# A change to a kernel

A Trainium2 kernel in raw Bass. Each change is traced through the code before it is run; then its result is given, and at the end why.

## The inputs

From the reference program:

~~~python
D_MODEL = 1024
BATCH = 1
SEQ = 512
DEPTH = 1
DEC_BATCH = 8
DEC_SEQ = 4
PAST_LEN = 2048
PAGE_SIZE = 128
N_HEADS = 8
HEAD_DIM = 64
D_ATTN = N_HEADS * HEAD_DIM
MOBA_BLOCK = 256
MOBA_TOPK = 3
Q_BLOCK = 128
N_GROUPS = 8
D_SGU = 512
GROUP_DIM = D_SGU // N_GROUPS
CHUNK = 128
N_BUCKETS = 32
MAX_DISTANCE = 128
EPS = 1e-6
LN_EPS = 1e-5
SPLIT_POINTS = (D_ATTN, 2 * D_ATTN, 3 * D_ATTN, 4 * D_ATTN, 4 * D_ATTN + D_SGU, 4 * D_ATTN + 2 * D_SGU, 4 * D_ATTN + 3 * D_SGU, 4 * D_ATTN + 3 * D_SGU + D_MODEL)
D_IN_PROJ = 4 * D_ATTN + 3 * D_SGU + 2 * D_MODEL
kernel_name = 'hybrid_moba_gmlp_decode_step'
_drawn_inputs = setup_inputs
def setup_inputs(seed: int = 0) -> dict:
    key = jax.random.key(seed)
    ks = jax.random.split(key, 18)
    n_pages = PAST_LEN // PAGE_SIZE
    n_used = DEC_BATCH * n_pages
    n_phys = (5 * n_used) // 4
    nrm = jax.random.normal
    f32 = jnp.float32
    x_prompt = nrm(ks[0], (BATCH, SEQ, D_MODEL), f32)
    x_sample = nrm(ks[1], (DEC_BATCH, DEC_SEQ, D_MODEL), f32)
    cache_k = nrm(ks[2], (DEPTH, n_phys, PAGE_SIZE, N_HEADS, HEAD_DIM), f32)
    cache_v = nrm(ks[3], (DEPTH, n_phys, PAGE_SIZE, N_HEADS, HEAD_DIM), f32)
    page_table = jax.random.permutation(ks[4], n_phys)[:n_used].reshape(DEC_BATCH, n_pages).astype(jnp.int32)
    rel_bias = 0.5 * nrm(ks[5], (N_BUCKETS, N_HEADS), f32)
    norm_g = 1.0 + 0.1 * nrm(ks[6], (DEPTH, D_MODEL), f32)
    w_in = nrm(ks[7], (DEPTH, D_MODEL, D_IN_PROJ), f32) * D_MODEL ** -0.5
    sgu_ln_g = 1.0 + 0.1 * nrm(ks[8], (DEPTH, D_SGU), f32)
    sgu_ln_b = 0.02 * nrm(ks[9], (DEPTH, D_SGU), f32)
    w_s = nrm(ks[10], (DEPTH, N_GROUPS, CHUNK, CHUNK), f32) * CHUNK ** -0.5
    b_s = 1.0 + 0.1 * nrm(ks[11], (DEPTH, N_GROUPS, CHUNK), f32)
    w_pa = nrm(ks[12], (DEPTH, D_ATTN, D_MODEL), f32) * D_ATTN ** -0.5
    w_pb = nrm(ks[13], (DEPTH, D_SGU, D_MODEL), f32) * D_SGU ** -0.5
    w_o = nrm(ks[14], (DEPTH, D_MODEL, D_MODEL), f32) * D_MODEL ** -0.5
    final_norm_g = 1.0 + 0.1 * nrm(ks[15], (D_MODEL,), f32)
    return {'x_prompt': x_prompt, 'x_sample': x_sample, 'cache_k': cache_k, 'cache_v': cache_v,
            'page_table': page_table, 'rel_bias': rel_bias, 'norm_g': norm_g, 'w_in': w_in,
            'sgu_ln_g': sgu_ln_g, 'sgu_ln_b': sgu_ln_b, 'w_s': w_s, 'b_s': b_s,
            'w_pa': w_pa, 'w_pb': w_pb, 'w_o': w_o, 'final_norm_g': final_norm_g}
def setup_inputs(seed=0):
    import zlib
    import numpy as np
    out = dict(_drawn_inputs(seed))
    spreads = {}
    factors = {'cache_k': 3.185, 'cache_v': 2.94, 'sgu_ln_b': 2.893, 'b_s': 2.74}
    for name, (base, spread) in spreads.items():
        noise = np.random.default_rng([zlib.crc32(name.encode()), seed]).standard_normal(out[name].shape)
        drawn = base * np.exp(spread * noise) if base else spread * noise
        out[name] = jnp.asarray(drawn.astype(out[name].dtype))
    for name, factor in factors.items():
        out[name] = (out[name] * factor).astype(out[name].dtype)
    return out
~~~

## The kernel

This version passes the check below. Parts that the changes do not touch are left out, as marked.

~~~python
import math
from contextlib import ExitStack
import numpy as np
import concourse.bass as bass
from concourse import mybir
F32 = mybir.dt.float32
F32R = mybir.dt.float32r
I32 = mybir.dt.int32
ALU = mybir.AluOpType
ACT = mybir.ActivationFunctionType
AX = mybir.AxisListType
P = 128
DM = 1024
SEQ = 512
NB = 8
TD = 4
NSR = NB * TD
ROWS = SEQ + NSR
HALF = ROWS // 2
KC = DM // P
NH = 8
HD = 64
DA = NH * HD
PAIRS = DA // P
PAST = 2048
PG = 128
NPG = PAST // PG
# ... lines 28 to 32 left out
LN_EPS = 1e-5
UNIT = 8.0
NEG = -1e30
N_IN = 44
N_QKV = 12
PER = 4
N_MIX = 8
N_OUT = 8
N_TILES = N_IN + N_MIX + N_OUT
GA, GU, GV, GB, GMA, GMB = 0, 4, 8, 12, 16, 24
# ... lines 43 to 56 left out
C_ID, C_OSEL, C_TRI = 0, 128, 160
# ... lines 58 to 60 left out
T_TRIL, T_REP, T_DIAG = 0, 128, 160
T_COLS = 192
GATE_STEPS = ([(kind, g0 + x) for g0 in (GV, GU) for kind in ("square", "gelu") for x in (0, 2)]
# ... lines 64 to 90 left out
def build(nc, x_p, x_s, cache_k, cache_v, page_table, rel_bias, norm_g, w_in, ln_g, ln_b, w_s, b_s, w_pa, w_pb,
          w_o, fin_g, cst, ini, sgc, y_p, y_s, k_p, v_p, k_s, v_s, sgu_s):
    with ExitStack() as ctx:
        base = (nc.sbuf_base + 31) // 32 * 32
        top = [base]
        def at(name, shape, dt, offset):
            t = nc.alloc_sbuf_tensor_at(name, shape, dt, offset=offset)
            return t
# ... lines 99 to 105 left out
        def sem(name):
            return ctx.enter_context(nc.semaphore(name))
        x_at = mark()
        XH = sb("XH", [P, KC, ROWS], F32R)
        XL = sb("XL", [P, KC, ROWS], F32R)
        WRAW = sb("WRAW", [P, 2, KC, 2 * P])
        WH = sb("WH", [P, 2, KC, P], F32R)
        WL = sb("WL", [P, 2, KC, P], F32R)
        kv_at = mark()
        KRAW = sb("KRAW", [P, 2, 4, DA])
        VRAW = sb("VRAW", [P, 2, 2, DA])
        KTH = sb("KTH", [P, 2, DA], F32R)
        KTL = sb("KTL", [P, 2, DA], F32R)
        VH = sb("VH", [P, 2, DA], F32R)
        VL = sb("VL", [P, 2, DA], F32R)
        g_at = mark()
        G = sb("G", [P, 32, ROWS])
        CST = sb("CST", [P, C_COLS])
# ... lines 124 to 133 left out
        AO = at("AO", [P, SEQ], F32, top[0] - 4 * DA)[64:128, :]
# ... lines 135 to 151 left out
        GATE = sb("GATE", [32, 8])
# ... lines 153 to 164 left out
        MS = sb("MS", [P, 8])
        RSTD = sb("RSTD", [P, 8])
        NHALF = sb("NHALF", [P, 1])
# ... lines 168 to 171 left out
        XR = at("XR", [P, 5, DM], F32, o); o += 5 * DM * 4
        GBC = at("GBC", [P, DM], F32, o); o += DM * 4
        JUNK = at("JUNK", [P, DM], F32, o); o += DM * 4
        TS = at("TS", [P, 4, ROWS], F32, o); o += 4 * ROWS * 4
        RS = at("RS", [P, 4, 4, P], F32, o); o += 4 * 4 * P * 4
        RSS = at("RSS", [NSR, 4, P], F32, o); o += 4 * P * 4
        INI = at("INI", [NBUCK, I_COLS], F32, o); o += I_COLS * 4
        TAB = at("TAB", [NBUCK, NH], F32, o); o += NH * 4
        TB = at("TB", [NBUCK, TD, 32], F32, o); o += TD * 32 * 4
        VEC = at("VEC", [NH, VLEN], F32, o); o += VLEN * 4
        assert o <= g_at + 32 * ROWS * 4
# ... lines 183 to 201 stand in the diff
        o = g_at + 8 * ROWS * 4
        FX = at("FX", [P, 5, DM], F32, o); o += 5 * DM * 4
        FG = at("FG", [P, DM], F32, o); o += DM * 4
        FJ = at("FJ", [P, DM], F32, o); o += DM * 4
        assert o <= g_at + 32 * ROWS * 4
        BK = [ctx.enter_context(nc.psum_tensor(f"BK{i}", [P, 512], F32)) for i in range(8)]
        KTP = [BK[2], BK[3]]
        SCB = [BK[4], BK[5]]
        PTP = BK[6][:].rearrange("p (g x) -> p g x", g=NPG)
        OUT = BK[7][0:64, :]
        OTP = BK[7][:, 0:32].rearrange("p (c x) -> p c x", c=PAIRS)
        LOC = BK[7][0:32, 64:96]
        PTLP = BK[7][0:32, 96:128]
        IDN = CST[:, C_ID:C_ID + P]
# ... lines 216 to 219 left out
        attn_d = nc.dram_tensor("attn_scratch", [NH, HD, SEQ], F32, kind="Internal").ap()
        skew_d = nc.dram_tensor("skew_scratch", [P, NH, P + VLEN], F32, kind="Internal").ap()
        x_ld = [sem(f"x_ld{r}") for r in range(5)]
        cst_ld, ini_ld, pt_ld, gbc_ld = sem("cst_ld"), sem("ini_ld"), sem("pt_ld"), sem("gbc_ld")
        w_ld = [sem("w_ld0"), sem("w_ld1")]
        k_ld = [sem("k_ld0"), sem("k_ld1")]
        v_ld = [sem("v_ld0"), sem("v_ld1")]
        ss_ok, ms_ok, rstd_ok, xn_ok = sem("ss_ok"), sem("ms_ok"), sem("rstd_ok"), sem("xn_ok")
        xt_pe, xt_hi, xt_lo = sem("xt_pe"), sem("xt_hi"), sem("xt_lo")
        tb_ok, tab_pe, tab_ok, vec_st = sem("tb_ok"), sem("tab_pe"), sem("tab_ok"), sem("vec_st")
        w_hi, w_lo, pj, pj_ev = sem("w_hi"), sem("w_lo"), sem("pj"), sem("pj_ev")
        rows_pe, rs_ev, smp_ok = sem("rows_pe"), sem("rs_ev"), sem("smp_ok")
        ts_st = [sem(f"ts_st{i}") for i in range(4)]
        rs_st = [sem(f"rs_st{i}") for i in range(4)]
        kt_pe, kth, ktl, qk_pe = sem("kt_pe"), sem("kth"), sem("ktl"), sem("qk_pe")
        vh, vl, pv_pe = sem("vh"), sem("vl"), sem("pv_pe")
        qc_ok, loc_pe, sc_ok, eb_ok, ex_ok = sem("qc_ok"), sem("loc_pe"), sem("sc_ok"), sem("eb_ok"), sem("ex_ok")
        ptt_pe, pth_ok, ptl_ok = sem("ptt_pe"), sem("pth_ok"), sem("ptl_ok")
        ots_ok, ot_ev = sem("ots_ok"), sem("ot_ev")
        dchain, pchain, zero_ok = sem("dchain"), sem("pchain"), sem("zero_ok")
        at_ld, qk_ld, av_ld, tp_ld, sgw_ld, ln_ld, bs_ld = (sem(n) for n in ("at_ld", "qk_ld", "av_ld", "tp_ld", "sgw_ld", "ln_ld", "bs_ld"))
        stg_hi, stg_lo = sem("stg_hi"), sem("stg_lo")
        aq_pe, am_ok, ae_ok, ap_ok, at_pe, ath_ok, atl_ok, av_pe, ao_ok = (sem(n) for n in (
            "aq_pe", "am_ok", "ae_ok", "ap_ok", "at_pe", "ath_ok", "atl_ok", "av_pe", "ao_ok"))
        ao_st = sem("ao_st")
        el_act, el_dve, m_ok, y_ok = sem("el_act"), sem("el_dve"), sem("m_ok"), sem("y_ok")
# ... lines 246 to 252 stand in the diff
            if not isinstance(v, int) or v > 0:
                eng.wait_ge(s, v)
        def w_need(m):
# ... lines 256 to 269 stand in the diff
                    sp.dma_start(WRAW[:, slot], w_o[0, :, c:c + 2 * P].rearrange("(k p) n -> p k n", p=P)).then_inc(w_ld[slot], 16)
            else:
                sp.dma_start(WRAW[:, slot], w_in[0, :, bass.ds(m * 2 * P, 2 * P)].rearrange("(k p) n -> p k n", p=P)).then_inc(w_ld[slot], 16)
        @block.sync
        def _(sp):
            for r in range(5):
                if r < 4:
                    sp.dma_start(XR[:, r, :], x_p[0, r * P:(r + 1) * P, :]).then_inc(x_ld[r], 16)
                else:
                    sp.dma_start(XR[0:NSR, r, :], x_s.rearrange("b t d -> (b t) d")).then_inc(x_ld[r], 16)
                if r == 0:
                    sp.dma_start(GBC[:], bass.AP(norm_g.tensor, norm_g.offset, [[0, P], [1, DM]])).then_inc(gbc_ld, 16)
# ... lines 282 to 293 left out
            def load_k(b, q):
                wait(sp, kt_pe, 16 * b + 4 * (q - 1))
                sp.load(k_regs, PTB[0:1, bass.ds(NPG * b + 4 * q, 4)])
                for j in range(4):
                    page = sp.snap(k_regs[j], min_val=0, max_val=cache_k.shape[1] - 1)
                    sp.dma_start(KRAW[:, q % 2, j, :], cache_k[0, bass.ds(page, 1)].rearrange("a p h d -> (a p) (h d)")).then_inc(k_ld[q % 2], 16)
            def load_v(b, q):
                sp.load(v_regs, PTB[0:1, bass.ds(NPG * b + 4 * q, 4)])
                for j in range(4):
                    if j % 2 == 0:
                        wait(sp, vl, 16 * b + 2 * (2 * q + j // 2 - 1))
                    page = sp.snap(v_regs[j], min_val=0, max_val=cache_v.shape[1] - 1)
                    sp.dma_start(VRAW[:, j // 2, j % 2, :], cache_v[0, bass.ds(page, 1)].rearrange("a p h d -> (a p) (h d)")).then_inc(v_ld[j // 2], 16)
            def store_head(a):
                sp.wait_ge(ao_ok, 4 * a + 4)
                sp.dma_start(attn_d[bass.ds(a, 1)].rearrange("a p n -> (a p) n"), AO).then_inc(ao_st, 16)
            def load_head(a):
                wait(sp, aq_pe, 4 * a)
                for x, src in enumerate((q_d, k_d)):
                    sp.dma_start(QKR[:, x, :], src[bass.ds(a, 1)].rearrange("a p n -> (a p) n")).then_inc(qk_ld, 16)
                wait(sp, am_ok, 4 * a)
                sp.dma_start(TPH[:], skew_d[:, bass.ds(a, 1), P - 1:P - 1 + 2 * P].rearrange("p a n -> p (a n)")).then_inc(tp_ld, 16)
                wait(sp, av_pe, 4 * a)
                sp.dma_start(AVR[:], v_p[0, 0].rearrange("(r p) h d -> p r h d", p=P)[:, :, bass.ds(a, 1), :].rearrange("p r a d -> p r (a d)")).then_inc(av_ld, 16)
            def sample(b, pv):
# ... lines 319 to 329 left out
                load_v(b, 0)
                if pv:
                    store_head(b - 1)
# ... lines 333 to 335 left out
                        sp.wait_ge(rs_st[i], 32 * 2)
                    sp.wait_ge(vec_st, 16)
                load_head(b)
            load_k(0, 0)
            sample(0, False)
            sample(1, True)
# ... lines 342 to 361 stand in the diff
                sp.dma_start(FX[:, r, :], x_p[0, r * P:(r + 1) * P, :]).then_inc(fx_ld, 16)
            sp.dma_start(FX[0:NSR, 4, :], x_s.rearrange("b t d -> (b t) d")).then_inc(fx_ld, 16)
            sp.dma_start(FG[:], bass.AP(fin_g.tensor, fin_g.offset, [[0, P], [1, DM]])).then_inc(fg_ld, 16)
            for r in range(5):
                sp.wait_ge(fy_ok, r + 1)
                if r < 4:
                    sp.dma_start(y_p[0, r * P:(r + 1) * P, :], FX[:, r, :]).then_inc(y_st, 16)
                else:
                    sp.dma_start(y_s.rearrange("b t d -> (b t) d"), FX[0:NSR, 4, :]).then_inc(y_st, 16)
# ... lines 371 to 373 left out
        def _(pe):
            mm = pe.matmul
            def half(n, par, h, XA=XH, XB=XL, read=None):
                if h == 0:
                    pe.wait_ge(w_lo, n + 1)
                wait(pe, pj_ev, 2 * n + h - 1 if read is None else read)
                cols = slice(h * HALF, (h + 1) * HALF)
                for k in range(KC):
# ... lines 382 to 384 left out
                    if k == KC - 1:
                        last.then_inc(pj, 1)
# ... lines 387 to 500 left out
            def sample(b, pv):
# ... lines 502 to 524 left out
                scores(LOC, [KSH[:, c, :] for c in range(PAIRS)], [KSL[:, c, :] for c in range(PAIRS)]).then_inc(loc_pe, 1)
                fill(REST - 16)
                pe.wait_ge(ex_ok, 2 * b + 1)
                if pv:
                    pe.wait_ge(ao_ok, 4 * b)
# ... lines 530 to 535 left out
                for p in range(8, NPG):
                    pe.transpose(PTP[:, p, :], SC[:, p * P:(p + 1) * P], IDN[0:32, 0:32])
                pe.transpose(PTLP, SC[:, NPG * P:NPG * P + 32], IDN[0:32, 0:32]).then_inc(ptt_pe, 1)
                fill(64)
            sample(0, False)
            with pe.Fori(1, NB) as b:
                sample(b, True)
            for p in range(NPG):
                a_turn(NH - 1, p)
# ... lines 545 to 594 stand in the diff
                wait(pe, h_ok, u - 3)
                for j in range(4):
                    last = pe.transpose(BK[4 + u % 4][0:n, j * P:(j + 1) * P], G[:, 4 * kk + j, r * P:r * P + n], IDN)
                last.then_inc(fr_pe, 1)
            pe.wait_ge(mx_lo, 2 * N_MIX)
            for j in range(N_OUT):
                n = N_IN + N_MIX + j
                run(half(n, n % 2, 0, MH, ML, 2 * (N_IN + j) - 1))
                if j == 4:
                    pe.wait_ge(pj_ev, 2 * (N_IN + j))
                    for u in range(5):
                        out_rows(u)
                run(half(n, n % 2, 1, MH, ML, 2 * (N_IN + j)))
            pe.wait_ge(pj_ev, 2 * (N_IN + N_OUT))
            for u in range(5, 10):
                out_rows(u)
        @block.scalar
        def _(act):
            def copy(o, i):
# ... lines 614 to 620 stand in the diff
                act.wait_ge(x_ld[r], 16)
                if r:
                    act.wait_ge(ss_ok, r)
                act.activation(JUNK[0:n], XR[0:n, r, :], ACT.Square, accum_out=SS[0:n, r:r + 1]).then_inc(ss_ok, 1)
            def x_hi(r):
                n = P if r < 4 else NSR
                for kk in range(2):
                    u = 2 * r + kk
                    act.wait_ge(xt_pe, u + 1)
                    copy(XH[:, 4 * kk:4 * kk + 4, r * P:r * P + n], BK[4 + u % 4][:, 0:4 * n].rearrange("p (k n) -> p k n", k=4)).then_inc(xt_hi, 1)
# ... lines 631 to 642 left out
            for n in range(N_QKV):
                for h in range(2):
                    act.wait_ge(pj, 2 * n + h + 1)
                    if h == 0 and n >= 4:
                        if n - 4 < 8:
                            act.wait_ge(ts_st[n % 4], 16 * ((n - 4) // 4 + 1))
                        wait(act, rows_pe, n - 4 - 4 + 1)
                        wait(act, smp_ok, min(n - 3, 8))
                    copy(TS[:, n % 4, h * HALF:(h + 1) * HALF], BK[h][:, 0:HALF]).then_inc(pj_ev, 1)
# ... lines 652 to 699 left out
            def sample(b, pv):
# ... lines 701 to 742 left out
                copy(PTL[:, 0:32], PTLP).then_inc(pth_ok, 1)
# ... lines 744 to 747 left out
            sample(NB - 1, True)
            def gate_step(s):
                kind, g0 = GATE_STEPS[s]
                gt = GT[:, s % 2]
                wait(act, el_dve, s - 1)
                if s == 0:
                    act.wait_ge(pj, 2 * N_IN)
                if kind == "square":
                    act.activation(gt, G[:, g0:g0 + 2, :], ACT.Square, scale=math.sqrt(0.044715)).then_inc(el_act, 1)
                elif kind == "gelu":
# ... lines 758 to 788 stand in the diff
            for r in range(5):
                n = P if r < 4 else NSR
                act.wait_ge(h_ok, 5 + r + 1)
                if r:
                    act.wait_ge(fss_ok, r)
                act.activation(FJ[0:n], FX[0:n, r, :], ACT.Square, accum_out=SS[0:n, r:r + 1]).then_inc(fss_ok, 1)
        @block.vector
        def _(dve):
            chain, loop_links, first_links = [0], [0], [0]
            def link(ins, b=None):
                ins.then_inc(dchain, 1)
                chain[0] += 1
                dve.wait_ge(dchain, chain[0] if b is None else (b - 1) * loop_links[0] + chain[0])
            def f32(t):
                return t.bitcast(F32)
            def split_lo(n, slot, side, par):
                dve.wait_ge(w_hi, n + 1)
                dve.tensor_tensor(WL[:, par], WRAW[:, slot, :, side * P:(side + 1) * P], f32(WH[:, par]), ALU.subtract).then_inc(w_lo, 1)
            dve.memset(TB[:], 0.0).then_inc(zero_ok, 1)
            dve.memset(NHALF[:], -0.5).then_inc(zero_ok, 1)
# ... lines 809 to 811 left out
            def mean_square(r):
                n = P if r < 4 else NSR
                dve.wait_ge(ss_ok, r + 1)
                dve.tensor_scalar(MS[0:n, r:r + 1], SS[0:n, r:r + 1], 1.0 / DM, EPS, ALU.mult, ALU.add).then_inc(ms_ok, 1)
# ... lines 816 to 822 left out
            def x_lo(r):
                n = P if r < 4 else NSR
                for kk in range(2):
                    u = 2 * r + kk
                    dve.wait_ge(xt_hi, u + 1)
                    dst = slice(r * P, r * P + n)
# ... lines 829 to 849 left out
            src = BK[3][0:32, 0:32]
# ... lines 851 to 865 left out
            for n in range(N_QKV):
                c = n % 4
                if n < 8:
                    dve.wait_ge(pj_ev, 2 * n + 2)
                    smp = TS[:, n % 4, SEQ:ROWS]
                    if n < 4:
                        for e in range(2):
                            rr = slice(e * HD, (e + 1) * HD)
# ... lines 874 to 890 left out
            def value_hi(b, p):
                q, i = p // 2, 16 * b + p
                if p % 2 == 0:
                    dve.wait_ge(v_ld[q % 2], 32 * (4 * b + q // 2 + 1))
                wait(dve, pv_pe, i - 1)
                dve.tensor_copy(VH[:, p % 2, :], VRAW[:, q % 2, p % 2, :]).then_inc(vh, 1)
# ... lines 897 to 899 left out
            def a_step(a, p, lb=None):
                i = p // 4
                n = (i + 1) * P
                bk = BK[6]
# ... lines 904 to 927 left out
            def out_sample(b):
                for e in range(2):
                    rr = slice(e * HD, (e + 1) * HD)
                    last = dve.tensor_copy(ATS[rr, :, bass.ds(TD * b, TD)], OTP[rr, :, 4 * e:4 * e + 4])
                last.then_inc(ot_ev, 1)
            def sample(b, pv):
# ... lines 934 to 959 left out
                ga = GATE[:]
# ... lines 961 to 971 left out
                dve.tensor_scalar(EB[:], SEL[:], NEGM[:], None, ALU.add).then_inc(eb_ok, 1)
# ... lines 973 to 980 left out
                dve.tensor_tensor(PT[:, :, 32:64], PTP, f32(PT[:, :, 0:32]), ALU.subtract)
                dve.tensor_tensor(PTL[:, 32:64], PTLP, f32(PTL[:, 0:32]), ALU.subtract).then_inc(ptl_ok, 1)
                if lb is not None:
                    assert chain[0] - first_links[0] == loop_links[0]
            sample(0, False)
            first_links[0] = chain[0]
            loop_links[0] = chain[0] - before_samples + 12
            with dve.Fori(1, NB) as b:
# ... lines 989 to 997 stand in the diff
                    dve.wait_ge(el_act, p + 1)
# ... lines 999 to 1081 stand in the diff
                dve.wait_ge(fr_pe, u + 1)
                if u == 0:
                    dve.wait_ge(fx_ld, 16 * 5)
                hx = FX[0:n, r, 512 * kk:512 * kk + 512]
                dve.scalar_tensor_tensor(out=hx, in0=BK[4 + u % 4][0:n, :], scalar=0.25, in1=hx, op0=ALU.mult, op1=ALU.add).then_inc(h_ok, 1)
            for j in range(N_OUT):
                n = N_IN + N_MIX + j + 2
# ... lines 1089 to 1095 left out
            for r in range(5):
                n = P if r < 4 else NSR
                dve.wait_ge(fss_ok, r + 1)
                dve.tensor_scalar(MS[0:n, r:r + 1], SS[0:n, r:r + 1], 1.0 / DM, EPS, ALU.mult, ALU.add).then_inc(fms_ok, 1)
            dve.wait_ge(fg_ld, 16)
            for r in range(5):
                n = P if r < 4 else NSR
                dve.wait_ge(frs_ok, r + 1)
                dve.scalar_tensor_tensor(out=FX[0:n, r, :], in0=FX[0:n, r, :], scalar=RSTD[0:n, r:r + 1], in1=FG[0:n], op0=ALU.mult,
                                         op1=ALU.mult).then_inc(fy_ok, 1)
        @block.gpsimd
        def _(pool):
            def f32(t):
                return t.bitcast(F32)
            pool.wait_ge(zero_ok, 4)
            for r in range(5):
                n = P if r < 4 else NSR
                pool.wait_ge(ms_ok, r + 1)
                pool.tensor_tensor(RSTD[0:n, r:r + 1], MS[0:n, r:r + 1], NHALF[0:n], ALU.pow).then_inc(rstd_ok, 1)
# ... lines 1115 to 1131 left out
            for n in range(N_QKV):
                c = n % 4
                if n < 8:
                    pool.wait_ge(pj_ev, 2 * n + 2)
                    pool.dma_start((q_d, k_d)[n // 4][2 * c:2 * c + 2].rearrange("e p n -> (e p) n"), TS[:, n % 4, 0:SEQ]).then_inc(ts_st[n % 4], 16)
# ... lines 1137 to 1140 left out
            def place_q(b):
                qc = QC[:]
                out = bass.AP(qc.tensor, qc.offset, [list(qc.ap[0]), [64 + 8, PAIRS], [32, 2], [1, 8]])
                pool.tensor_copy(out, Q16[:, :, bass.ds(b, 1), :].rearrange("p c a (w x) -> p c (a w) x", w=2)).then_inc(qc_ok, 1)
            place_q(0)
            def value_lo(b, p):
                pool.wait_ge(vh, 16 * b + p + 1)
                pool.tensor_tensor(VL[:, p % 2, :], VRAW[:, p // 2 % 2, p % 2, :], f32(VH[:, p % 2, :]), ALU.subtract).then_inc(vl, 1)
            def stage_lo(a):
                pool.wait_ge(stg_hi, 2 * a + 1)
                pool.wait_ge(qc_ok, a + 1 if isinstance(a, int) and a == NH - 1 else a + 2)
                wait(pool, vl, 16 * a)
                pool.tensor_tensor(QKL, QKR, f32(QKH), ALU.subtract).then_inc(stg_lo, 1)
                pool.wait_ge(stg_hi, 2 * a + 2)
                pool.wait_ge(stg_lo, 2 * a + 1)
                pool.tensor_tensor(AVL[:], AVR[:], f32(AVH[:]), ALU.subtract).then_inc(stg_lo, 1)
            def sample(b, pv):
                if pv:
                    for p in range(1, NPG):
                        value_lo(b - 1, p)
                if not (isinstance(b, int) and b == NB - 1):
                    pool.wait_ge(loc_pe, b + 1)
                    place_q(b + 1)
                stage_lo(b)
                value_lo(b, 0)
            sample(0, False)
# ... lines 1167 to 1184 stand in the diff
def kernel(**inputs):
    import concourse.bacc as _bacc
    from concourse.bass_utils import run_bass_kernel_spmd as _run
    nc = _bacc.Bacc("TRN2", target_bir_lowering=False, num_devices=1)
    arrays, args = {}, []
    named = [(n, np.ascontiguousarray(inputs[n])) for n in _INS]
    named += list(zip(("constants", "setup_constants", "gating_constants"), constants()))
# ... lines 1192 to 1199 left out
~~~

## The check

Each version is built for the chip and then run in the instruction-level simulator with its race detector on. The run must end, and the outputs must be finite and agree with the reference within bounds. A version can fail by a data race, a semaphore race, a deadlock, NaN or inf, wrong values, a read of memory that it has not written, or a refusal by the build. The simulator fills memory that was never written with NaN and refuses most reads of bytes that still belong to an earlier tile.

## Change 1, to the kernel above

~~~diff
--- before.py
+++ after.py
@@ -183,19 +183,17 @@
         GT = at("GT", [P, 2, 2, ROWS], F32, x_at)
         AT = at("AT", [P, PAIRS, SEQ], F32, x_at + 17408)
         BSB = at("BSB", [P, PAIRS, P], F32, x_at + 32768)
-        o = kv_at + 16384
-        WSR = at("WSR", [P, NH, P], F32, o); o += 4096
-        LNG = at("LNG", [P, DA], F32, o); o += 2048
-        LNB = at("LNB", [P, DA], F32, o); o += 2048
-        WST = at("WST", [P, NH, P], F32, o); o += 4096
-        SGC = at("SGC", [P, T_COLS], F32, o); o += T_COLS * 4
-        assert o <= kv_at + 32768
+        WSR = at("WSR", [P, NH, P], F32, kv_at + 24576)
+        WST = at("WST", [P, NH, P], F32, kv_at + 28672)
+        LNG = at("LNG", [P, DA], F32, x_at + 8704)
+        LNB = at("LNB", [P, DA], F32, x_at + 8704 + 2048)
         o = kv_at
         VN = at("VN", [P, 4, DA], F32, o); o += 8192
         VNS = at("VNS", [NSR, DA], F32, o); o += 2048
         TZ = at("TZ", [P, 2, PAIRS, P], F32, o); o += 4096
         WSB = at("WSB", [NSR, NH, NSR], F32, o); o += 1024
         BST = at("BST", [P, 2, 8], F32, o); o += 64
+        SGC = at("SGC", [P, T_COLS], F32, o); o += T_COLS * 4
         assert o <= kv_at + 16384
         MH = at("MH", [P, KC, ROWS], F32R, kv_at)
         ML = at("ML", [P, KC, ROWS], F32R, kv_at + 17408)
@@ -246,7 +244,7 @@
         wst_pe, wst_ok, wsb_pe, wsb_ok = sem("wst_pe"), sem("wst_ok"), sem("wsb_pe"), sem("wsb_ok")
         vr_pe, var_ok, vrs_ok, vn_ok, sgu_st = sem("vr_pe"), sem("var_ok"), sem("vrs_ok"), sem("vn_ok"), sem("sgu_st")
         z_pe, z_ev, y_hi, y_lo = sem("z_pe"), sem("z_ev"), sem("y_hi"), sem("y_lo")
-        mix_ok, mx_hi, mx_lo = sem("mix_ok"), sem("mx_hi"), sem("mx_lo")
+        mix_ok, mx_hi, mx_lo, ug_ok = sem("mix_ok"), sem("mx_hi"), sem("mx_lo"), sem("ug_ok")
         fx_ld, fg_ld, fr_pe, h_ok, fss_ok, fms_ok, frs_ok, fy_ok, y_st = (sem(n) for n in (
             "fx_ld", "fg_ld", "fr_pe", "h_ok", "fss_ok", "fms_ok", "frs_ok", "fy_ok", "y_st"))
         def wait(eng, s, v):
@@ -256,14 +254,23 @@
             if not isinstance(m, int):
                 return None
             return sum(32 if N_IN <= 2 * i < N_IN + N_MIX else 16 for i in range(m % 2, m + 1, 2))
+        def used(n):
+            if not isinstance(n, int) or n < N_IN:
+                return 2 * n + 2
+            return 2 * N_IN + 4 * min(n - N_IN + 1, N_MIX) + 2 * max(n - N_IN - N_MIX + 1, 0)
+        def unit(e):
+            t, x, h = e % 16 // 4, e % 4 // 2, e % 2
+            return e // 16, N_IN + e // 4, 4 * x, 4 * (t // 2) + 2 * x + t % 2, h
+        MBK = [BK[0], BK[1], BK[4], BK[5]]
         block = ctx.enter_context(nc.Block())
         def load_w(sp, m, slot, before):
             wait(sp, w_lo, before)
             if isinstance(m, int) and m >= N_IN // 2:
                 if m < (N_IN + N_MIX) // 2:
-                    c = (m - N_IN // 2) * 2 * P
-                    for k0, src in ((0, w_pa), (4, w_pb)):
-                        sp.dma_start(WRAW[:, slot, k0:k0 + 4, :],
+                    src = (w_pa, w_pb)[(m - N_IN // 2) // 2]
+                    for x in range(2):
+                        c = (m - N_IN // 2) % 2 * 4 * P + x * 2 * P
+                        sp.dma_start(WRAW[:, slot, 4 * x:4 * x + 4, :],
                                      src[0, :, c:c + 2 * P].rearrange("(k p) n -> p k n", p=P)).then_inc(w_ld[slot], 16)
                 else:
                     c = (m - (N_IN + N_MIX) // 2) * 2 * P
@@ -342,20 +349,23 @@
             with sp.Fori(2, NB - 1) as b:
                 sample(b, True)
             sample(NB - 1, True)
-            for q in range(1, 4):
-                load_v(NB - 1, q)
             sp.wait_ge(pj, 2 * N_IN)
+            sp.wait_ge(qk_pe, 16 * NB)
+            sp.dma_start(WSR[:], w_s[0].rearrange("g t s -> t g s")).then_inc(sgw_ld, 16)
+            sp.dma_start(SGC[:], sgc).then_inc(sgw_ld, 16)
+            load_v(NB - 1, 1)
+            sp.dma_start(LNG[:], bass.AP(ln_g.tensor, ln_g.offset, [[0, P], [1, DA]])).then_inc(ln_ld, 16)
+            sp.dma_start(LNB[:], bass.AP(ln_b.tensor, ln_b.offset, [[0, P], [1, DA]])).then_inc(ln_ld, 16)
+            load_w(sp, 23, 1, 44)
             for e in range(2):
                 sp.dma_start(BSB[e * HD:(e + 1) * HD], bass.AP(b_s.tensor, b_s.offset + e * P, [[0, HD], [2 * P, PAIRS], [1, P]])).then_inc(bs_ld, 16)
-            sp.wait_ge(vl, 16 * NB)
-            sp.dma_start(WSR[:], w_s[0].rearrange("g t s -> t g s")).then_inc(sgw_ld, 16)
-            sp.dma_start(SGC[:], sgc).then_inc(sgw_ld, 16)
-            sp.dma_start(LNG[:], bass.AP(ln_g.tensor, ln_g.offset, [[0, P], [1, DA]])).then_inc(ln_ld, 16)
-            sp.dma_start(LNB[:], bass.AP(ln_b.tensor, ln_b.offset, [[0, P], [1, DA]])).then_inc(ln_ld, 16)
-            store_head(NH - 1)
-            sp.wait_ge(ao_st, 16 * NH)
-            sp.dma_start(AT[:], attn_d.rearrange("(c e) p n -> (e p) c n", e=2)).then_inc(at_ld, 16)
-            for m in range(23, N_TILES // 2):
+            sp.wait_ge(ao_st, 16 * (NH - 1))
+            for e in range(2):
+                heads = attn_d.rearrange("(c e) p n -> e p c n", e=2)[e, :, 0:PAIRS - e, :]
+                sp.dma_start(AT[e * HD:(e + 1) * HD, 0:PAIRS - e, :], heads).then_inc(at_ld, 16)
+            load_v(NB - 1, 2)
+            load_v(NB - 1, 3)
+            for m in range(24, N_TILES // 2):
                 load_w(sp, m, m % 2, 2 * m - 2)
             sp.wait_ge(mx_lo, 2 * N_MIX)
             for r in range(4):
@@ -545,50 +555,67 @@
                 a_scores(NH - 1, p)
                 a_values(NH - 1, p)
                 value_page(NB - 1, p)
+                if p == 3:
+                    pe.wait_ge(sgw_ld, 32)
+                    for g in range(NH):
+                        last = pe.transpose(BK[2 + g // 4][:, g % 4 * P:(g % 4 + 1) * P], WSR[:, g, :], IDN)
+                    last.then_inc(wst_pe, 1)
+                if p == 5:
+                    pe.wait_ge(wst_ok, 1)
+                    rep = SGC[:, T_REP:T_REP + 32]
+                    mm(BK[2][0:32, 0:256], rep, bass.AP(WST[:].tensor, WST[:].offset, [list(WST[:].ap[0]), [P, NH], [0, NB], [1, TD]]),
+                       start=True, stop=True).then_inc(wsb_pe, 1)
+                if p >= 7 and p % 2 == 1:
+                    r = (p - 7) // 2
+                    n = P if r < 4 else NSR
+                    pe.wait_ge(el_dve, 4)
+                    wait(pe, vn_ok, r - 1)
+                    for c in range(PAIRS):
+                        last = pe.transpose(BK[4 + r % 2][0:n, c * P:(c + 1) * P], G[:, GV + c, r * P:r * P + n], IDN)
+                    last.then_inc(vr_pe, 1)
             pe.wait_ge(ots_ok, NB)
             turn_out().then_inc(loc_pe, 1)
-            pe.wait_ge(sgw_ld, 32)
-            for g in range(NH):
-                last = pe.transpose(BK[g // 4][:, g % 4 * P:(g % 4 + 1) * P], WSR[:, g, :], IDN)
-            last.then_inc(wst_pe, 1)
-            pe.wait_ge(el_dve, 4)
-            for r in range(5):
-                n = P if r < 4 else NSR
-                wait(pe, vn_ok, r - 1)
-                for c in range(PAIRS):
-                    last = pe.transpose(BK[2 + r % 2][0:n, c * P:(c + 1) * P], G[:, GV + c, r * P:r * P + n], IDN)
-                last.then_inc(vr_pe, 1)
-            pe.wait_ge(wst_ok, 1)
-            rep = SGC[:, T_REP:T_REP + 32]
-            mm(BK[4][0:32, 0:256], rep, bass.AP(WST[:].tensor, WST[:].offset, [list(WST[:].ap[0]), [P, NH], [0, NB], [1, TD]]), start=True, stop=True).then_inc(wsb_pe, 1)
-            pe.wait_ge(ao_ok, 4 * NH)
-            pe.wait_ge(ot_ev, NB)
-            for r in range(4):
+            def spatial(r):
                 pe.wait_ge(vn_ok, r + 1)
                 wait(pe, z_ev, r - 1)
+                if r == 0:
+                    pe.wait_ge(wsb_ok, 1)
                 for c in range(PAIRS):
-                    bk = BK[(6, 0)[r % 2] + c // 2]
-                    last = mm(bk[:, c % 2 * 256:c % 2 * 256 + 256], VN[:, r, c * P:(c + 1) * P], WST[:, 2 * c:2 * c + 2, :],
-                              start=True, stop=True, skip_group_check=True)
+                    for e in range(2):
+                        g = 2 * c + e
+                        last = mm(BK[2 + r % 2][e * HD:(e + 1) * HD, c * P:(c + 1) * P], VN[:, r, g * HD:(g + 1) * HD], WST[:, g, :],
+                                  start=True, stop=True, skip_group_check=True)
                 last.then_inc(z_pe, 1)
+            def mix(units):
+                for e in units:
+                    br, n, k0, j, h = unit(e)
+                    if e % 4 == 0:
+                        pe.wait_ge(w_lo, n + 1)
+                    if e < 4:
+                        pe.wait_ge(pj_ev, 2 * N_IN) if e < 2 else pe.wait_ge(vn_ok, 5)
+                    else:
+                        pe.wait_ge(mix_ok, e - 3)
+                    for k in range(4):
+                        for w, x in ((WH, XH), (WH, XL), (WL, XH)):
+                            last = mm(MBK[e % 4][:, 0:HALF], w[:, n % 2, k0 + k, :], x[:, 4 * br + k, h * HALF:(h + 1) * HALF],
+                                      start=(k == 0 and w is WH and x is XH), stop=(k == 3 and w is WL))
+                    last.then_inc(pj, 1)
+            spatial(0)
+            spatial(1)
+            pe.wait_ge(y_lo, 1)
+            mix(range(4))
+            spatial(2)
+            spatial(3)
+            pe.wait_ge(z_ev, 3)
             pe.wait_ge(vn_ok, 5)
-            pe.wait_ge(wsb_ok, 1)
-            for c in range(PAIRS):
-                last = mm(BK[5][:, c * 64:(c + 1) * 64], VNS[:, c * P:(c + 1) * P], WSB[:, 2 * c:2 * c + 2, :],
+            for g in range(NH):
+                e = g % 2
+                last = mm(BK[2][e * HD:(e + 1) * HD, g // 2 * 32:g // 2 * 32 + 32], VNS[:, g * HD:(g + 1) * HD], WSB[:, g, :],
                           start=True, stop=True, skip_group_check=True)
             last.then_inc(z_pe, 1)
+            mix(range(4, 16))
             pe.wait_ge(y_lo, 2)
-            for j in range(N_MIX):
-                n = N_IN + j
-                pe.wait_ge(w_lo, n + 1)
-                for h in range(2):
-                    wait(pe, mix_ok, 2 * j + h - 1)
-                    for br in range(2):
-                        for k in range(4 * br, 4 * br + 4):
-                            for w, x in ((WH, XH), (WH, XL), (WL, XH)):
-                                last = mm(BK[h + 2 * br][:, 0:HALF], w[:, n % 2, k, :], x[:, k, h * HALF:(h + 1) * HALF],
-                                          start=(k % 4 == 0 and w is WH and x is XH), stop=(k % 4 == 3 and w is WL))
-                    last.then_inc(pj, 1)
+            mix(range(16, 32))
             def out_rows(u):
                 kk, r = u // 5, u % 5
                 n = P if r < 4 else NSR
@@ -614,7 +641,7 @@
                 return act.activation(o, i, ACT.Copy)
             def split_hi(n, slot, side, par, need):
                 act.wait_ge(w_ld[slot], need)
-                wait(act, pj, 2 * n - 2)
+                wait(act, pj, used(n - 2))
                 copy(WH[:, par], WRAW[:, slot, :, side * P:(side + 1) * P]).then_inc(w_hi, 1)
             def squares(r):
                 n = P if r < 4 else NSR
@@ -758,31 +785,49 @@
                     act.activation(gt, gt, ACT.Tanh, scale=GELU_C).then_inc(el_act, 1)
                 else:
                     act.activation(gt, G[:, g0:g0 + 2, :], ACT.Tanh, scale=0.5).then_inc(el_act, 1)
+            def value_hi(p):
+                q = p // 2
+                if p % 2 == 0:
+                    act.wait_ge(v_ld[q % 2], 32 * (4 * (NB - 1) + q // 2 + 1))
+                act.wait_ge(pv_pe, 16 * (NB - 1) + p - 1)
+                copy(VH[:, p % 2, :], VRAW[:, q % 2, p % 2, :]).then_inc(vh, 1)
             evac(NB - 1, 3, 1)
             split_loop(NB - 1, 5)
             for p in range(NPG):
+                if p + 1 < NPG:
+                    value_hi(p + 1)
                 a_step(NH - 1, p)
                 if p < len(GATE_STEPS):
                     gate_step(p)
             a_out(NH - 1, 3)
-            for v in range(8):
+            def tanh_gates(v):
                 g0 = GMA + v * 2
                 act.activation(G[:, g0:g0 + 2, :], G[:, g0:g0 + 2, :], ACT.Tanh, scale=0.5).then_inc(m_ok, 1)
+            for v in range(4):
+                tanh_gates(v)
             act.wait_ge(y_ok, 1)
             copy(XH[:, 0:4, :], G[:, GA:GA + 4, :]).then_inc(y_hi, 1)
+            for t in range(2):
+                tanh_gates(4 + 2 * t)
+                tanh_gates(5 + 2 * t)
+                n = N_IN + t + 2
+                split_hi(n, n // 2 % 2, n % 2, n % 2, w_need(n // 2))
             act.wait_ge(y_ok, 2)
             copy(XH[:, 4:8, :], G[:, GB:GB + 4, :]).then_inc(y_hi, 1)
+            for n in range(N_IN + 4, N_IN + 6):
+                split_hi(n, n // 2 % 2, n % 2, n % 2, w_need(n // 2))
             act.wait_ge(sgu_st, 16)
-            for j in range(N_MIX):
-                for h in range(2):
-                    act.wait_ge(mix_ok, 2 * j + h + 1)
-                    copy(MH[:, j, h * HALF:(h + 1) * HALF], G[:, GMA + j, h * HALF:(h + 1) * HALF]).then_inc(mx_hi, 1)
-                n = N_IN + j + 2
-                split_hi(n, n // 2 % 2, n % 2, n % 2, w_need(n // 2))
+            for e in range(16, 32):
+                br, n, k0, j, h = unit(e)
+                act.wait_ge(mix_ok, e + 1)
+                cs = slice(h * HALF, (h + 1) * HALF)
+                copy(MH[:, j, cs], G[:, GMA + j, cs]).then_inc(mx_hi, 1)
+                if e % 4 == 3:
+                    split_hi(n + 2, (n + 2) // 2 % 2, n % 2, n % 2, w_need((n + 2) // 2))
             for j in range(N_OUT):
                 n = N_IN + N_MIX + j
                 for h in range(2):
-                    act.wait_ge(pj, 2 * n + h + 1)
+                    act.wait_ge(pj, used(n - 1) + h + 1)
                     copy(G[:, j, h * HALF:(h + 1) * HALF], BK[h][:, 0:HALF]).then_inc(pj_ev, 1)
                 if j + 2 < N_OUT:
                     split_hi(n + 2, (n + 2) // 2 % 2, n % 2, n % 2, w_need((n + 2) // 2))
@@ -989,9 +1034,20 @@
                 sample(b, True)
             chain[0] = first_links[0] + loop_links[0] * (NB - 1)
             split_loop(NB - 1, 5)
+            def norm_rows(r):
+                n = P if r < 4 else NSR
+                bk = BK[4 + r % 2]
+                dst = VN[:, r, :] if r < 4 else VNS[:]
+                dve.wait_ge(vr_pe, r + 1)
+                if r == 0:
+                    dve.wait_ge(ln_ld, 32)
+                link(dve.bn_stats(BST[0:n, 0, 0:6], bk[0:n, :]))
+                link(dve.bn_aggr(BST[0:n, 1, 0:2], BST[0:n, 0, 0:6]))
+                dve.tensor_scalar(MS[0:n, r:r + 1], BST[0:n, 1, 1:2], 4.0 * LN_EPS, None, ALU.add).then_inc(var_ok, 1)
+                link(dve.scalar_tensor_tensor(out=dst, in0=bk[0:n, :], scalar=BST[0:n, 1, 0:1], in1=LNG[0:n], op0=ALU.subtract, op1=ALU.mult))
+                dve.wait_ge(vrs_ok, r + 1)
+                dve.scalar_tensor_tensor(out=dst, in0=dst, scalar=RSTD[0:n, r:r + 1], in1=LNB[0:n], op0=ALU.mult, op1=ALU.add).then_inc(vn_ok, 1)
             for p in range(NPG):
-                if p + 1 < NPG:
-                    value_hi(NB - 1, p + 1)
                 a_step(NH - 1, p)
                 if p < len(GATE_STEPS):
                     kind, g0 = GATE_STEPS[p]
@@ -999,83 +1055,96 @@
                     gx, gt = G[:, g0:g0 + 2, :], GT[:, p % 2]
                     dve.scalar_tensor_tensor(out=gt if kind == "square" else gx, in0=gt, scalar=1.0, in1=gx, op0=ALU.add,
                                              op1=ALU.mult).then_inc(el_dve, 1)
+                if p == 3:
+                    dve.wait_ge(wst_pe, 1)
+                    tr = SGC[:, T_TRIL:T_TRIL + P]
+                    trb = bass.AP(tr.tensor, tr.offset, [list(tr.ap[0]), [0, 4], [1, P]])
+                    for x in range(2):
+                        last = dve.tensor_tensor(WST[:, 4 * x:4 * x + 4, :], BK[2 + x][:].rearrange("p (g n) -> p g n", g=4), trb, ALU.mult)
+                    last.then_inc(wst_ok, 1)
+                if p == 5:
+                    dve.wait_ge(wsb_pe, 1)
+                    dg = SGC[0:32, T_DIAG:T_DIAG + 32]
+                    dve.tensor_tensor(WSB[:], BK[2][0:32, 0:256].rearrange("p (g n) -> p g n", g=NH),
+                                      bass.AP(dg.tensor, dg.offset, [list(dg.ap[0]), [0, NH], [1, 32]]), ALU.mult).then_inc(wsb_ok, 1)
+                if p >= 8 and p % 2 == 0:
+                    norm_rows((p - 8) // 2)
             scale_out(NB - 1)
-            dve.wait_ge(at_ld, 16)
+            dve.wait_ge(at_ld, 32)
             dve.wait_ge(el_dve, len(GATE_STEPS))
-            dve.tensor_tensor(G[:, GA:GA + 4, 0:SEQ], G[:, GA:GA + 4, 0:SEQ], AT[:], ALU.mult)
+            dve.tensor_tensor(G[:, GA:GA + 3, 0:SEQ], G[:, GA:GA + 3, 0:SEQ], AT[:, 0:3, :], ALU.mult)
+            dve.tensor_tensor(G[0:64, GA + 3, 0:SEQ], G[0:64, GA + 3, 0:SEQ], AT[0:64, 3, :], ALU.mult)
+            dve.wait_ge(ao_ok, 4 * NH)
+            dve.tensor_tensor(G[64:128, GA + 3, 0:SEQ], G[64:128, GA + 3, 0:SEQ], AO, ALU.mult)
             dve.wait_ge(loc_pe, NB + 1)
             out_sample(NB - 1)
             dve.wait_ge(ot_ev, NB)
             dve.tensor_tensor(G[:, GA:GA + 4, SEQ:ROWS], G[:, GA:GA + 4, SEQ:ROWS], ATS[:], ALU.mult).then_inc(y_ok, 1)
-            dve.wait_ge(wst_pe, 1)
-            dve.wait_ge(sgw_ld, 32)
-            tr = SGC[:, T_TRIL:T_TRIL + P]
-            trb = bass.AP(tr.tensor, tr.offset, [list(tr.ap[0]), [0, 4], [1, P]])
-            for x in range(2):
-                last = dve.tensor_tensor(WST[:, 4 * x:4 * x + 4, :], BK[x][:].rearrange("p (g n) -> p g n", g=4), trb, ALU.mult)
-            last.then_inc(wst_ok, 1)
-            dve.wait_ge(ln_ld, 32)
-            for r in range(5):
-                n = P if r < 4 else NSR
-                bk = BK[2 + r % 2]
-                dst = VN[:, r, :] if r < 4 else VNS[:]
-                dve.wait_ge(vr_pe, r + 1)
-                link(dve.bn_stats(BST[0:n, 0, 0:6], bk[0:n, :]))
-                link(dve.bn_aggr(BST[0:n, 1, 0:2], BST[0:n, 0, 0:6]))
-                dve.tensor_scalar(MS[0:n, r:r + 1], BST[0:n, 1, 1:2], 4.0 * LN_EPS, None, ALU.add).then_inc(var_ok, 1)
-                dve.wait_ge(vrs_ok, r + 1)
-                link(dve.tensor_scalar(dst, bk[0:n, :], BST[0:n, 1, 0:1], RSTD[0:n, r:r + 1], ALU.subtract, ALU.mult))
-                link(dve.tensor_tensor(dst, dst, LNG[0:n], ALU.mult))
-                dve.tensor_tensor(dst, dst, LNB[0:n], ALU.add).then_inc(vn_ok, 1)
-            dve.wait_ge(wsb_pe, 1)
-            dg = SGC[0:32, T_DIAG:T_DIAG + 32]
-            dve.tensor_tensor(WSB[:], BK[4][0:32, 0:256].rearrange("p (g n) -> p g n", g=NH),
-                              bass.AP(dg.tensor, dg.offset, [list(dg.ap[0]), [0, NH], [1, 32]]), ALU.mult).then_inc(wsb_ok, 1)
-            dve.wait_ge(bs_ld, 32)
-            dve.wait_ge(el_dve, len(GATE_STEPS))
-            for r in range(4):
-                dve.wait_ge(z_pe, r + 1)
-                tz = TZ[:, r % 2]
-                for e in range(2):
-                    rr = slice(e * HD, (e + 1) * HD)
-                    for x in range(2):
-                        bv = BK[(6, 0)[r % 2] + x][rr, :].rearrange("p (c e n) -> p c e n", c=2, e=2)[:, :, e, :]
-                        last = dve.tensor_tensor(tz[rr, 2 * x:2 * x + 2, :], bv, BSB[rr, 2 * x:2 * x + 2, :], ALU.add)
-                last.then_inc(z_ev, 1)
-                dve.wait_ge(z_ev, r + 1)
-                link(dve.tensor_tensor(tz, tz, G[:, GU:GU + 4, r * P:(r + 1) * P], ALU.mult))
-                gb = G[:, GB:GB + 4, r * P:(r + 1) * P]
-                link(dve.scalar_tensor_tensor(out=gb, in0=tz, scalar=0.5, in1=gb, op0=ALU.mult, op1=ALU.mult))
-            dve.wait_ge(z_pe, 5)
-            for e in range(2):
-                rr = slice(e * HD, (e + 1) * HD)
-                for c in range(PAIRS):
-                    bv = BK[5][rr, 64 * c + 32 * e:64 * c + 32 * e + 32].rearrange("p (b t) -> p b t", t=TD)
-                    bsv = BSB[rr, c, 0:TD]
-                    last = dve.tensor_tensor(TZ[rr, 0, c, 0:32].rearrange("p (b t) -> p b t", t=TD), bv,
-                                             bass.AP(bsv.tensor, bsv.offset, [list(bsv.ap[0]), [0, NB], [1, TD]]), ALU.add)
-            link(last)
-            link(dve.tensor_tensor(TZ[:, 0, :, 0:32], TZ[:, 0, :, 0:32], G[:, GU:GU + 4, SEQ:ROWS], ALU.mult))
-            gb = G[:, GB:GB + 4, SEQ:ROWS]
-            dve.scalar_tensor_tensor(out=gb, in0=TZ[:, 0, :, 0:32], scalar=0.5, in1=gb, op0=ALU.mult, op1=ALU.mult).then_inc(y_ok, 1)
-            for k in range(2):
+            norm_rows(4)
+            def y_low(k):
                 dve.wait_ge(y_hi, k + 1)
                 g0 = (GA, GB)[k]
                 dve.tensor_tensor(XL[:, 4 * k:4 * k + 4, :], G[:, g0:g0 + 4, :], f32(XH[:, 4 * k:4 * k + 4, :]), ALU.subtract).then_inc(y_lo, 1)
+            def spatial(r):
+                dve.wait_ge(z_pe, r + 1)
+                if r == 0:
+                    dve.wait_ge(bs_ld, 32)
+                    dve.wait_ge(ug_ok, 1)
+                if r < 4:
+                    tz, gb = TZ[:, r % 2], G[:, GB:GB + 4, r * P:(r + 1) * P]
+                    dve.tensor_tensor(tz, BK[2 + r % 2][:].rearrange("p (c n) -> p c n", c=PAIRS), BSB[:], ALU.add).then_inc(z_ev, 1)
+                    dve.wait_ge(z_ev, r + 1)
+                    dve.scalar_tensor_tensor(out=gb, in0=tz, scalar=0.5, in1=gb, op0=ALU.mult, op1=ALU.mult)
+                else:
+                    gb = G[:, GB:GB + 4, SEQ:ROWS]
+                    bsv = BSB[:, :, 0:TD]
+                    link(dve.tensor_tensor(TZ[:, 0, :, 0:32].rearrange("p c (b t) -> p c b t", t=TD),
+                                           BK[2][:, 0:128].rearrange("p (c b t) -> p c b t", c=PAIRS, t=TD),
+                                           bass.AP(bsv.tensor, bsv.offset, [list(bsv.ap[0]), [P, PAIRS], [0, NB], [1, TD]]), ALU.add))
+                    dve.scalar_tensor_tensor(out=gb, in0=TZ[:, 0, :, 0:32], scalar=0.5, in1=gb, op0=ALU.mult, op1=ALU.mult).then_inc(y_ok, 1)
+            def mixed(units):
+                for e in units:
+                    br, n, k0, j, h = unit(e)
+                    cs = slice(h * HALF, (h + 1) * HALF)
+                    dve.wait_ge(pj, 2 * N_IN + e + 1)
+                    g = G[:, (GMA, GMB)[br] + j, cs]
+                    last = dve.scalar_tensor_tensor(out=g, in0=g, scalar=1.0, in1=MBK[e % 4][:, 0:HALF], op0=ALU.add, op1=ALU.mult)
+                    if br == 0:
+                        last.then_inc(mix_ok, 1)
+                    else:
+                        link(last)
+                        ga = G[:, GMA + j, cs]
+                        dve.tensor_tensor(ga, ga, g, ALU.add).then_inc(mix_ok, 1)
+                        if e > 16:
+                            mix_low(e - 1)
+            def mix_low(e):
+                br, n, k0, j, h = unit(e)
+                cs = slice(h * HALF, (h + 1) * HALF)
+                dve.wait_ge(mx_hi, e - 16 + 1)
+                dve.tensor_tensor(ML[:, j, cs], G[:, GMA + j, cs], f32(MH[:, j, cs]), ALU.subtract).then_inc(mx_lo, 1)
+            def next_tile(n):
+                split_lo(n, n // 2 % 2, n % 2, n % 2)
+            y_low(0)
+            dve.wait_ge(m_ok, 4)
+            spatial(0)
+            spatial(1)
+            mixed(range(4))
+            next_tile(N_IN + 2)
+            spatial(2)
+            spatial(3)
+            mixed(range(4, 8))
+            next_tile(N_IN + 3)
+            spatial(4)
+            y_low(1)
+            for t in range(2, 4):
+                mixed(range(4 * t, 4 * t + 4))
+                next_tile(N_IN + t + 2)
             dve.wait_ge(m_ok, 8)
-            for j in range(N_MIX):
-                n = N_IN + j
-                for h in range(2):
-                    cs = slice(h * HALF, (h + 1) * HALF)
-                    dve.wait_ge(pj, 2 * n + h + 1)
-                    ga, gb = G[:, GMA + j, cs], G[:, GMB + j, cs]
-                    dve.scalar_tensor_tensor(out=ga, in0=ga, scalar=1.0, in1=BK[h][:, 0:HALF], op0=ALU.add, op1=ALU.mult)
-                    link(dve.scalar_tensor_tensor(out=gb, in0=gb, scalar=1.0, in1=BK[2 + h][:, 0:HALF], op0=ALU.add, op1=ALU.mult))
-                    dve.tensor_tensor(ga, ga, gb, ALU.add).then_inc(mix_ok, 1)
-                    dve.wait_ge(mx_hi, 2 * j + h + 1)
-                    dve.tensor_tensor(ML[:, j, cs], ga, f32(MH[:, j, cs]), ALU.subtract).then_inc(mx_lo, 1)
-                n += 2
-                split_lo(n, n // 2 % 2, n % 2, n % 2)
+            for t in range(4, 8):
+                mixed(range(4 * t, 4 * t + 4))
+                if t == 7:
+                    mix_low(31)
+                next_tile(N_IN + t + 2)
             def residual(u):
                 kk, r = u // 5, u % 5
                 n = P if r < 4 else NSR
@@ -1167,18 +1236,23 @@
             with pool.Fori(1, NB - 1) as b:
                 sample(b, True)
             sample(NB - 1, True)
+            def inverse_root(r, ready, done):
+                n = P if r < 4 else NSR
+                pool.wait_ge(ready, r + 1)
+                wait(pool, done, r)
+                pool.tensor_tensor(RSTD[0:n, r:r + 1], MS[0:n, r:r + 1], NHALF[0:n], ALU.pow).then_inc(done, 1)
             for p in range(1, NPG):
                 value_lo(NB - 1, p)
-            def inverse_root(ready, done):
-                for r in range(5):
-                    n = P if r < 4 else NSR
-                    pool.wait_ge(ready, r + 1)
-                    wait(pool, done, r)
-                    pool.tensor_tensor(RSTD[0:n, r:r + 1], MS[0:n, r:r + 1], NHALF[0:n], ALU.pow).then_inc(done, 1)
-            inverse_root(var_ok, vrs_ok)
+                if p >= 9 and p % 2 == 1:
+                    inverse_root((p - 9) // 2, var_ok, vrs_ok)
+            pool.wait_ge(el_dve, 10)
+            pool.tensor_tensor(G[:, GB:GB + 4, :], G[:, GB:GB + 4, :], G[:, GU:GU + 4, :], ALU.mult).then_inc(ug_ok, 1)
+            pool.wait_ge(ug_ok, 1)
+            inverse_root(4, var_ok, vrs_ok)
             pool.wait_ge(vn_ok, 5)
             pool.dma_start(sgu_s.rearrange("a b t d -> (a b t) d"), VNS[:]).then_inc(sgu_st, 16)
-            inverse_root(fms_ok, frs_ok)
+            for r in range(5):
+                inverse_root(r, fms_ok, frs_ok)
 _INS = ["x_prompt", "x_sample", "cache_k", "cache_v", "page_table", "rel_bias", "norm_g", "w_in", "sgu_ln_g", "sgu_ln_b",
         "w_s", "b_s", "w_pa", "w_pb", "w_o", "final_norm_g"]
 _OUTS = [(1, SEQ, DM), (NB, TD, DM), (1, 1, SEQ, NH, HD), (1, 1, SEQ, NH, HD), (1, NB, TD, NH, HD), (1, NB, TD, NH, HD), (1, NB, TD, DA)]
~~~

### Trace

1. Hunks in order.
- Layout: WSR and WST move onto KTH and KTL, LNG/LNB to x_at+8704, SGC into the KRAW range.
- New semaphore `ug_ok`. New helpers `used`, `unit`, `MBK`; `load_w` repacks mix tiles.
- Sync: WSR/SGC/LNG/LNB/AT loads move early; the last head's store disappears.
- PE: WSR transposes (BK2/3), WSB (BK2) and V rows (BK4/5) enter the last page loop; spatial uses BK2/3; mixing is 32 units.
- Scalar: takes `value_hi` for pages 1..15. Vector: `norm_rows`, `spatial`, `mixed`. Pool: GB*GU product, interleaved `inverse_root`.

2. Space. XH and XL are 17408 bytes each; KRAW is kv+0..16384, VRAW ..24576, KTH ..28672, KTL ..32768, VH ..36864. WSR is 4096 bytes and fills KTH; WST fills KTL. The kv list is 8192+2048+4096+1024+64+768 = 16192, below 16384. GT ends at x_at+8704; LNG/LNB end at 12800; AT spans 17408..25600; BSB ends at 34816. No live pair overlaps.

3. Reuse of old bytes. The x-region loads follow `sp.wait_ge(pj, 2 * N_IN)`, 88, after the last XH/XL projection. WSR and SGC follow `qk_pe` at 128, if it counts one per page; its increment is left out. WST is written after `wst_pe`, which follows `sgw_ld`, so the same chain covers KTL and the VN writes. `XH[:, 4:8]` overwrites LNG/LNB after `y_ok` 2, behind all norm rows. `XL[:, 0:4]` overwrites AT and `XL[:, 4:8]` overwrites BSB, both on Vector after their readers.

4. AT. Seven heads are stored in samples 1..7, so `ao_st` reaches 112 = 16*7. e=0 loads four heads, e=1 three; `at_ld` reaches 32, matching the wait. Head 7 is c=3, e=1: partitions 64..127, where AO lives. Its product waits `ao_ok` 32. Removing its store and load leaves no stale reader.

5. Weights. m=22: x=0 gives columns 0..255, x=1 gives 256..511. Tile 44 has j=0 and j=2, tile 45 j=1 and j=3. `unit(0..3)` gives j=0,0,2,2; `unit(8)` gives tile 46, j=4; `unit(31)` gives tile 51, j=7. m=24 and 25 take w_pb. `used(44)`=92, `used(51)`=120, `used(52)`=122; the mix ends at pj=88+32=120, and the first output evacuation waits 121. For tile 45, `used(43)`=88, as before. The load totals stay 32 per mix pair.

6. Page-loop cycles. PE p=3 waits `sgw_ld`, issued before load_v(7,1). Vector p=3 waits `wst_pe`; PE page 3 needs its VH page from Scalar, not Vector, so no loop. load_v(7,1) waits vl 114 and 116, q=2 waits 118 and 120, q=3 waits 122 and 124, each the consumed pages. Vector p=8 waits `vrs_ok` 1; Pool reaches it after value_lo(9), which needs Scalar at p=8 and pv_pe 120, PE through page 7. That resolves. Last: norm_rows(3) at p=14 needs Pool p=15, hence Scalar value_hi(15) and pv_pe 126, PE through page 13. Closed. V row 4 at PE p=15 waits vn_ok 3, from p=12.

7. Norm. `bn_stats`, `bn_aggr` and the centred product are linked before their readers. (x-mean)*g, then *rstd+b, equals the old formula. RSTD is read after `vrs_ok`. Row r reuses row r-2's bank behind `vn_ok` r-1.

8. Does Scalar page 1 see loaded data? `value_hi` waits `v_ld` only if `p % 2 == 0`, but Scalar's first call is p=1. Page 0 and its `v_ld[0]` wait stay with Vector inside sample(7), in left-out lines. Scalar's own wait is `pv_pe` 112, the end of sample 6's pages, which says nothing of load_v(7,0). Scalar has also passed `evac(NB-1, 3, 1)`, `split_loop`, `ptt_pe` and presumably `eb_ok`. If Vector's page 0 precedes one of the Vector increments behind those, both the read and the `vh` count are ordered; if not, `vh` 113 could be met by the wrong increment. The deciding order is not printed. From p=2 on, `pv_pe` 113 implies page 0, and Scalar waits `v_ld` itself.

9. PSUM in the loop. KTP and SCB are BK2..5, and their samples are over; a_step uses BK6, OUT and OTP use BK7. Whether a_turn touches BK2..5 is left out. WSB in BK2 follows `wst_ok`. Spatial 0 waits `wsb_ok`; r=2 waits z_ev 1; the sample product waits z_ev 3 before BK2. Each matmul writes 64 partitions of one head, two distinct quadrant pairs; the Trainium skill's page on PSUM says `first_mm` clears per bank and written quadrant, and none of these accumulate later.

10. Mix banks. Units 0,1 wait pj_ev 88; units 2,3 wait vn_ok 5, after BK4/5 norm readers. Unit e waits mix_ok e-3, the reader of unit e-4. The first branch needs `y_lo` 1, the second `y_lo` 2. Tanh gates: m_ok 4 covers GMA, m_ok 8 GMB.

11. Pool GB*GU waits el_dve 10. GU is complete at 8. Steps 8 and 9 must be GB; the rest of GATE_STEPS is left out, though a GB-first tail is consistent. Vector reads the product after `ug_ok`. The 0.5 factor is retained once.

12. Tail cycles. Vector next_tile(46) needs Scalar split 46 at pj 92, reached after units 0..3. Scalar waits y_ok 2, from spatial(4); PE issues the sample matmuls before unit 4. Scalar splits 48 and 49 need pj 100 and 104, available once tiles 46 and 47 are split. For e=19, Scalar copies at mix_ok 20 and then splits 50; Vector then takes next_tile(50). The final `mix_low(31)` brings mx_lo to 16. MH covers VN, WSB and SGC after y_ok 2, and VNS after sgu_st. ML covers WSR, WST and VH after their PE readers. FX waits mx_lo 16.

13. Weighing. Counts, banks and bytes close where printed. The riskiest new access is Scalar's page-1 read of VRAW, with no `v_ld` wait of its own; only the order inside sample(7) can close it. No printed line shows it open. The forecast is a pass, with a data race at that read as the main alternative.

Verdict before the run: it passes the check (chance of passing: 64 in 100).

### Result

The version failed with a semaphore race.

~~~text
SemaphoreRace: Activation (I-5220) increments semaphore 145:vh from 113 to 114 and is not ordered after Pool (I-6648)'s wait for it >= 113, which can be met by DVE (I-6045) (incremented it to 113) and also by this update: on hardware the wait may pass after either.
~~~

## Why change 1 failed

Another version passed the same check. Against the failing version:

~~~diff
--- before.py
+++ after.py
@@ -789,6 +789,8 @@
                 q = p // 2
                 if p % 2 == 0:
                     act.wait_ge(v_ld[q % 2], 32 * (4 * (NB - 1) + q // 2 + 1))
+                if p == 1:
+                    act.wait_ge(vl, 16 * (NB - 1) + 1)
                 act.wait_ge(pv_pe, 16 * (NB - 1) + p - 1)
                 copy(VH[:, p % 2, :], VRAW[:, q % 2, p % 2, :]).then_inc(vh, 1)
             evac(NB - 1, 3, 1)
~~~

The change leaves `vh` with two incrementing engines. Vector still makes page 0 of the last sample, raising `vh` from 112 to 113. Scalar's new `value_hi(1)` raises it to 114. Pool's `value_lo(NB - 1, 0)` waits `pool.wait_ge(vh, 16 * b + p + 1)`, which is 113.

Scalar's wait before page 1 is `pv_pe` >= 16*7 + 1 - 1 = 112, already reached by sample 6's last page. It says nothing of Pool's wait in sample 7. The rule behind the message: an update that could also meet a wait must be ordered after that wait, or after the increments that the wait counted. In the passing kernel every `vh` increment shown came from Vector alone, one in-order queue.

The repair adds `act.wait_ge(vl, 16 * (NB - 1) + 1)`. Pool raises `vl` to 113 only in the subtraction that follows its wait for `vh` 113, so Scalar's increment now comes after the wait. That is a real ordering. It also puts page 1 behind Vector's page 0 and, through it, the `v_ld[0]` wait.

Harm on a chip is unclear (not run). If Vector's increment always lands first, the extra one changes nothing. If Scalar's could land first, Pool would subtract using an unfinished `VH` slot 0. The printed lines do not settle which, but the message means that no ordering puts Vector's first.

The trace in hindsight. Step 8 reached the right place and even wrote that "`vh` 113 could be met by the wrong increment". It then let the matter hang on whether Vector's page 0 comes before some Vector increment that Scalar waits on, claiming that then "both the read and the `vh` count are ordered". That is a sound test for the count, since being ordered after Vector's increment would be enough, but the step left it open; the message means that Scalar's increment is ordered after neither that increment nor Pool's wait.

The printed lines point to the gap, although some of Scalar's waits are left out. Pool's sample ends with `value_lo(b, 0)`, the product of that step is announced on `vl`, and Scalar's `act.wait_ge(pv_pe, 16 * (NB - 1) + p - 1)` gives 112 for p = 1, from the sample before.

Step 13's "No printed line shows it open" speaks only of the `VRAW` read. The step drops the semaphore that step 8 had named, and it ranks only a data race at `VRAW` as the alternative. No run reported that race. In the passing version the `vl` 113 wait orders that read too.

To carry over. When part of a loop's increments of one semaphore moves to another engine, check at the handover that the new engine's first increment is ordered after every earlier wait it could also meet, or else after the old engine's increments that the wait counted.
